# A change to a kernel

A Trainium2 kernel in raw Bass. Each change is traced through the code before it is run; then its result is given, and at the end why.

## The inputs

From the reference program:

~~~python
D_MODEL = 2048
BATCH = 1
SEQ = 256
DEPTH = 1
HEAD_DIM = 128
HEADS = 4
GROUP_W = HEADS * HEAD_DIM
D_MIX = 4 * GROUP_W
N_SOFTMAX_HEADS = 2 * HEADS
MLSTM_CHUNK = 64
MLSTM_CONV = 4
MOBA_BLOCK = 256
MOBA_TOPK = 3
MOBA_QC = 16
RET_CHUNK = 128
NSA_CMP_LEN = 32
NSA_CMP_STRIDE = 16
NSA_SEL_BLOCK = 64
NSA_SEL_TOPN = 4
NSA_WINDOW = 512
NSA_QC = 32
WIN_QBLOCK = 128
N_GROUPS = 4
EXPERTS_PER_GROUP = 8
N_EXPERTS = N_GROUPS * EXPERTS_PER_GROUP
TOP_K_IN_GROUP = 2
D_EXPERT = 512
MOE_BLOCK = 128
NORM_EPS = 1e-6
NEG = -1e30
BIG = 1e9
D_IN = sum(w for _, w in IN_LAYOUT)
kernel_name = 'hybrid_mlstm_moba_retnet_nsa_hmoe'
_drawn_inputs = setup_inputs
def setup_inputs(seed: int = 0) -> dict:
    key = jax.random.key(seed)
    keys = iter(jax.random.split(key, 40))
    def nrm(shape, scale):
        return jax.random.normal(next(keys), shape, jnp.float32) * scale
    L, D, H, DH = DEPTH, D_MODEL, HEADS, HEAD_DIM
    f_bias = jnp.linspace(3.0, 6.0, H, dtype=jnp.float32)[None, :] + nrm((L, H), 0.1)
    return {
        'x': nrm((BATCH, SEQ, D), 1.0),
        'c': nrm((BATCH, D), 1.0),
        'norm1_g': 1.0 + nrm((L, D), 0.02),
        'norm2_g': 1.0 + nrm((L, D), 0.02),
        'ada_w': nrm((L, D, 6 * D), 0.5 * D ** -0.5),
        'ada_b': nrm((L, 6 * D), 0.01),
        'w_in': nrm((L, D, D_IN), D ** -0.5),
        'mlstm_gate_b': jnp.stack([nrm((L, H), 0.1), f_bias], axis=1),
        'mlstm_conv_w': nrm((L, MLSTM_CONV, 2 * GROUP_W), MLSTM_CONV ** -0.5),
        'mlstm_out_g': 1.0 + nrm((L, DH), 0.02),
        'moba_qk_g': 1.0 + nrm((L, 2, DH), 0.02),
        'ret_out_g': 1.0 + nrm((L, DH), 0.02),
        'nsa_q_g': 1.0 + nrm((L, DH), 0.02),
        'nsa_k_g': 1.0 + nrm((L, 3, DH), 0.02),
        'nsa_cmp_pos': nrm((L, 2, NSA_CMP_LEN, DH), 0.02),
        'nsa_cmp_w1': nrm((L, 2, NSA_CMP_LEN * DH, DH), (NSA_CMP_LEN * DH) ** -0.5),
        'nsa_cmp_w2': nrm((L, 2, DH, DH), DH ** -0.5),
        'w_out': nrm((L, D_MIX, D), D_MIX ** -0.5),
        'router_g_w': nrm((L, D, N_GROUPS), D ** -0.5),
        'router_g_b': nrm((L, N_GROUPS), 0.01),
        'router_e_w': nrm((L, D, N_EXPERTS), D ** -0.5),
        'router_e_b': nrm((L, N_EXPERTS), 0.01),
        'exp_w1': nrm((L, N_EXPERTS, D, D_EXPERT), D ** -0.5),
        'exp_w3': nrm((L, N_EXPERTS, D, D_EXPERT), D ** -0.5),
        'exp_w2': nrm((L, N_EXPERTS, D_EXPERT, D), D_EXPERT ** -0.5),
    }
def setup_inputs(seed=0):
    import zlib
    import numpy as np
    out = dict(_drawn_inputs(seed))
    spreads = {}
    factors = {'norm1_g': 7.024,
     'norm2_g': 5.386,
     'ada_b': 5.35,
     'mlstm_out_g': 8.0,
     'moba_qk_g': 8.0,
     'ret_out_g': 8.0,
     'nsa_q_g': 8.0,
     'nsa_k_g': 8.0,
     'nsa_cmp_pos': 8.0,
     'router_g_b': 8.0,
     'router_e_b': 8.0}
    for name, (base, spread) in spreads.items():
        noise = np.random.default_rng([zlib.crc32(name.encode()), seed]).standard_normal(out[name].shape)
        drawn = base * np.exp(spread * noise) if base else spread * noise
        out[name] = jnp.asarray(drawn.astype(out[name].dtype))
    for name, factor in factors.items():
        out[name] = (out[name] * factor).astype(out[name].dtype)
    return out
~~~

## The kernel

This version passes the check below. Parts that the changes do not touch are left out, as marked.

~~~python
from contextlib import ExitStack
import numpy as np
import concourse.bass as bass
from concourse import mybir
F32 = mybir.dt.float32
I32 = mybir.dt.int32
ALU = mybir.AluOpType
ACT = mybir.ActivationFunctionType
AX = mybir.AxisListType.X
P = 128
D = 2048
T = 256
TT = T // P
KT = D // P
H = 4
DH = 128
GW = H * DH
NE = 32
NG = 4
EPG = NE // NG
DE = 512
N_CMP = T // 16 - 1
CMP_LEN = 32
EPS = 1e-6
NEG = -1e30
QSCALE = float(DH) ** -0.5
LAYOUT = (('m_q', GW), ('m_k', GW), ('m_v', GW), ('m_o', GW), ('m_i', H), ('m_f', H),
# ... lines 28 to 30 left out
COL = {}
# ... lines 32 to 35 left out
NX = 2 * H + 3 * H
N_COLS = 88 + 64 + 64 + 2
CONST = {}
# ... lines 39 to 44 left out
NCONST = _o
N_FIRST = CONST['alibi'][0]
N_EARLY = CONST['decay'][0]
N_PAIRED = 8
ADA_LATER = [16, 12, 17, 13, 18, 14, 19, 15, 8, 9, 10, 11, 20, 21, 22, 23]
N_ADA = N_PAIRED + len(ADA_LATER)
ADA_LAST = N_ADA - 1
N_SUMMED = N_ADA - 4
EARLY_COLS = 2 * 3 * GW
EARLY = ('n_kc', 'n_vc', 'n_q')
ORDER = [('extras', 0), ('blocks', 0), ('ada', 8),
         ('chunk', 'n_ks'), ('gates', 0), ('cmp_hid', 0), ('norm', 'n_q'), ('ada', 9),
         ('chunk', 'n_vs'), ('cmp_out', 0), ('turn', 'n_q'), ('norm', 'n_ks'), ('ada', 10),
         ('chunk', 'n_kw'), ('cmp_kT', 0), ('cmp_scores', 0), ('turn', 'n_ks'), ('ada', 11),
         ('chunk', 'n_vw'), ('cmp_pT', 0), ('cmp_pv', 0), ('scores', 'slc'), ('norm', 'n_kw'), ('ada', 12),
         ('chunk', 'm_q'), ('turn', 'n_kw'), ('turn_p', 'slc'), ('ada', 13), ('conv', 'm_q'),
         ('chunk', 'm_k'), ('pv', 'slc'), ('ada', 14), ('conv', 'm_k'),
         ('chunk', 'm_v'), ('scores', 'win'), ('ada', 15),
         ('chunk', 'm_o'), ('turn_p', 'win'), ('pv', 'win'), ('ada', 16),
         ('chunk', 'b_v'), ('m_decay', 0), ('ada', 17),
         ('chunk', 'r_v'), ('turn_y', 'n'), ('m_scores', 0), ('ada', 18),
         ('chunk', 'b_q'), ('ada', 19), ('m_pv', 0), ('norm', 'b_q'),
         ('chunk', 'b_k'), ('ada', 20), ('turn', 'b_q'), ('turn_y', 'm'), ('norm', 'b_k'),
         ('chunk', 'r_q'), ('ada', 21), ('turn', 'b_k'), ('scores', 'moba'),
         ('chunk', 'r_k'), ('ada', 22), ('turn_p', 'moba'),
         ('chunk', 'r_g'), ('pv', 'moba'), ('r_scores', 0), ('turn_y', 'b'), ('r_pv', 0), ('turn_y', 'r')]
def place_sums(order):
    placed, waiting = [], []
    for step, arg in order:
        placed.append((step, arg))
        if step == 'ada':
            waiting.append(arg)
        elif step == 'chunk':
            placed += [('ada_sum', n) for n in waiting if n < N_SUMMED]
            waiting = []
    assert not waiting
    return placed
ORDER = place_sums(ORDER)
CHUNKS = list(EARLY) + [a for s, a in ORDER if s == 'chunk']
NORMS = [a for s, a in ORDER if s == 'norm']
MIXED = 'nmbr'
MIX_Y = {'m': 0, 'b': 1, 'r': 2, 'n': 3}
def part_of(n):
    return ADA_LATER[n - N_PAIRED] // 4, ADA_LATER[n - N_PAIRED] % 4
def weight_stream():
    items = []
    for n in range(N_PAIRED):
        items += [('ada', n, 0), ('ada', n, 1)]
    for step, arg in ORDER:
        if step in ('chunk', 'ada', 'cmp_hid'):
            items += [('cmp' if step == 'cmp_hid' else step, arg, 0), ('cmp' if step == 'cmp_hid' else step, arg, 1)]
    for n in range(D // 512):
        items += [('wout', n, 0), ('wout', n, 1)]
        if n == 0:
            items += [('ada', ADA_LAST, 0), ('ada', ADA_LAST, 1)]
    return items
STREAM = weight_stream()
RING = 5
HALF = 8 * 512
PER_GROUP = 24
EXPERT_BASE = len(STREAM)
def by_vector(item):
    return item[0] == 'ada' and (item[1] >= N_PAIRED or item[2] == 0)
def halves_used(i):
    v = sum(by_vector(STREAM[j]) for j in range(i))
    return i - v, v
FIRST_FILLS = [len(range(i, EXPERT_BASE, RING)) for i in range(RING)]
SLOT_OF = [*range(9), *range(8), *range(6), 8]
EXPERT_SLOTS = 9
PE_BASE = halves_used(EXPERT_BASE)[0]
SEMAPHORES = (
# ... lines 116 to 134 left out
def constants():
    c = np.zeros((P, NCONST), np.float32)
    def put(name, a):
        o, w = CONST[name]
        c[:, o:o + w] = np.asarray(a, np.float32).reshape(P, w)
# ... lines 140 to 145 left out
    put('iota', np.tile(np.arange(1, 33), (P, 1)))
# ... lines 147 to 160 left out
def build_program(nc, a, out):
    with ExitStack() as ctx:
        def sb(name, cols, dt=F32):
            return ctx.enter_context(nc.sbuf_tensor(name, [P, cols], dt))
        def psum(name, cols):
            return ctx.enter_context(nc.psum_tensor(name, [P, cols], F32))
# ... lines 167 to 175 left out
        PPY = sb("PPY", HALF)
        PA, PB, yb = PPY[:, 0:1536], PPY[:, 1536:3072], PPY[:, 3072:4096]
# ... lines 178 to 198 left out
        W = psum("W", 2048)
        M = psum("M", 1536)
        A = psum("A", 512)
# ... lines 202 to 204 left out
        YT = buf_x[:].rearrange("p (k t) -> p k t", k=KT)
        negmask = Z[:, 5120:5376]
        def const(name):
            o, w = CONST[name]
            return consts[:, o:o + w]
# ... lines 210 to 212 left out
        def slot(i):
            return Z[:, i * 1024:(i + 1) * 1024]
# ... lines 215 to 222 left out
        def heads(ap):
            return ap.rearrange("p (h t) -> p h t", h=H)
        def tth(ap):
            return ap.rearrange("p (a d) -> p a d", d=DH)
        CA_C, CA_N1, CA_N2, CA_CONV, CA_G = 0, 16, 32, 48, 80
        GAIN = {'m': CA_G, 'b_q': CA_G + 1, 'b_k': CA_G + 2, 'r': CA_G + 3, 'n_q': CA_G + 4,
                'cmp': CA_G + 5, 'n_ks': CA_G + 6, 'n_kw': CA_G + 7}
        used = [0]
        def sm(n):
            o = used[0]
            used[0] += n
            assert used[0] <= 512
            return small[:, o:o + n]
# ... lines 236 to 251 left out
        sem = {name: ctx.enter_context(nc.semaphore(name)) for name in SEMAPHORES}
        slot_full = [sem[f"slot_full{s}"] for s in range(RING)]
        half_used = sem["half_used"]
        def chunk_no(name):
            return CHUNKS.index(name) + 1
        def item_done(eng, kind, arg):
            if arg in EARLY:
                eng.wait_ge(sem["early_used"], N_PAIRED)
            else:
                eng.wait_ge(half_used, halves_used(STREAM.index((kind, arg, 1)) + 1)[0])
        def chunk_psum(name):
            n = CHUNKS.index(name)
            if n == 2:
                return M[:, 0:1024]
            o = 1024 * ((n if n < 2 else n - 1) % 2)
            return W[:, o:o + 1024]
        def kview(ap):
            return ap.rearrange("(k p) n -> p k n", p=P)
        h2T = Z[:, 0:4096].rearrange("p (k t) -> p k t", k=KT)
        XT = g1b[:].rearrange("p (k j) -> p k j", k=KT)
# ... lines 272 to 274 left out
        GT = tmp[:, 512:768]
# ... lines 276 to 288 left out
        def expert_arrives(eng, it, j):
            place, full, before = expert_ring[SLOT_OF[j]]
            eng.wait_ge(full, 16 * SLOT_OF.count(SLOT_OF[j]) * it + 16 * (before + SLOT_OF[:j + 1].count(SLOT_OF[j])))
            return place
        def halves_since(j):
            return next(d for d in range(1, PER_GROUP + 1) if SLOT_OF[(j - d) % PER_GROUP] == SLOT_OF[j])
        def load_rounds(eng):
            eng.wait_ge(sem["rounds_ready"], 1)
            return eng.value_load(cnt_i[0:1, 0:1], min_val=1, max_val=T // 32)
        block = ctx.enter_context(nc.Block())
        @block.sync
        def _(sp):
            def early_rows(n):
                if n >= 2:
                    sp.wait_ge(sem["early_used"], n - 1)
                sp.dma_start(early[n % 2], a['early'][n]).then_inc(sem[f"early_full{n % 2}"], 16)
# ... lines 305 to 317 left out
            def expert_half(g, j):
                q, part, hf = j // 6, j % 6 // 2, j % 2
                place, full, _ = expert_ring[SLOT_OF[j]]
                w = a[('exp_w1', 'exp_w3', 'exp_w2')[part]]
                sp.dma_start(place, w[4 * g + q, hf]).then_inc(full, 16)
            for j in range(PER_GROUP):
                if j == 0:
                    sp.wait_ge(sem["y_ready"], MIXED.index("r") + 1)
                elif j == 2:
                    sp.wait_ge(sem["y_turned"], MIXED.index("r") + 1)
                elif 3 <= j < 8:
                    sp.wait_ge(half_used, PE_BASE - RING + j - 2)
# ... lines 330 to 346 left out
        def _(pool):
            pool.memset(minus_half, -0.5).then_inc(sem["exponent_ready"], 1)
            pool.wait_ge(sem["exponent_ready"], 1)
            def rsqrt(v):
                return pool.tensor_tensor(v, v, minus_half[0:v.shape[0], 0:v.shape[1]], ALU.pow)
# ... lines 352 to 361 left out
            for step, arg in ORDER:
# ... lines 363 to 365 left out
                elif step == 'norm':
                    pool.wait_ge(sem["norm_ms"], NORMS.index(arg) + 1)
                    rsqrt(rst).then_inc(sem["norm_rstd"], 1)
                elif step in ('m_pv', 'r_pv'):
# ... lines 370 to 397 left out
        def _(pe):
            half = [0]
            def half_arrives():
                i = half[0]
                pe.wait_ge(slot_full[i % RING], 16 * (i // RING + 1))
                return ring[i % RING]
            def half_done(ins):
                ins.then_inc(half_used, 1)
                half[0] += 1
            def turn_x():
                for b in range(4):
                    if b == 0:
                        pe.wait_ge(sem["xhat_ready1"], 2)
                    if b >= 2:
                        pe.wait_ge(sem["xT_copied1"], b - 1)
                    for k in range(4):
                        for tt in range(TT):
                            o = (b % 2) * 1024 + k * T + tt * P
                            ins = pe.transpose(W[:, o:o + P], xs[:, tt, (4 * b + k) * P:(4 * b + k + 1) * P], ident)
                    ins.then_inc(sem["xT_turned1"], 1)
            def ada_products(n):
                if n == 0:
                    pe.wait_ge(sem["csil_ready"], 1)
                else:
                    pe.wait_ge(sem["ada_combined"], n)
                half[0] += 1
                w = half_arrives()
                for k in range(8):
                    j = k % 4
                    ins = pe.matmul(A[32 * j:32 * j + 32, :], csil[:, 32 * k:32 * k + 32],
                                    w[:, 512 * k:512 * k + 512], start=(k < 4), stop=(k >= 4))
                half_done(ins)
            def ada_combine(n):
                if n < N_PAIRED:
                    pe.wait_ge(sem["ada_added"], n + 1)
                else:
                    pe.wait_ge(sem["ada_half_used"], N_PAIRED + 2 * (n - N_PAIRED + 1))
                    pe.wait_ge(sem["ada_combined"], n)
                part = ada_s[n % 2]
                if n >= N_PAIRED and part_of(n)[0] == 2:
                    pe.matmul(A[:], ones, part[:], start=True, stop=True).then_inc(sem["ada_summed"], 1)
                else:
                    for b in range(4):
                        ins = pe.matmul(A[:, b:b + 1], part[:, b * P:(b + 1) * P], ones[:, 0:1], start=True, stop=True)
                    ins.then_inc(sem["ada_summed"], 1)
            def early_turned(name, n, w, first):
                dst = chunk_psum(name)
                for h in range(H):
                    for k in range(2):
                        kk = 2 * n + k
                        ins = pe.matmul(dst[:, h * T:h * T + T], w[:, first + 512 * k + h * P:first + 512 * k + h * P + P],
                                        hT[:, kk, :], start=(kk == 0 and h % 2 == 0), stop=(kk == KT - 1),
                                        skip_group_check=True)
                return ins
            def early_plain(name, n, k, w, first):
                dst = chunk_psum(name)
                for tt in range(TT):
                    kk = 2 * n + k
                    ins = pe.matmul(dst[:, tt * 512:tt * 512 + 512], hT[:, kk, tt * P:tt * P + P],
                                    w[:, first + 512 * k:first + 512 * k + 512], start=(kk == 0), stop=(kk == KT - 1))
                return ins
            def chunk_half(name, hf):
                n = CHUNKS.index(name)
                if hf == 0:
                    pe.wait_ge(sem["chunk_copied"], {3: 1, 4: 2}.get(n, n - 1))
                dst = chunk_psum(name)
                w = half_arrives()
                if name in ('m_q', 'm_k', 'r_q', 'r_k'):
                    for h in range(H):
                        for k in range(8):
                            kk = 8 * hf + k
                            ins = pe.matmul(dst[:, h * T:h * T + T],
                                            w[:, 512 * k + h * P:512 * k + h * P + P], hT[:, kk, :],
                                            start=(kk == 0 and h % 2 == 0), stop=(kk == KT - 1),
                                            skip_group_check=True)
                else:
                    for k in range(8):
                        for tt in range(TT):
                            kk = 8 * hf + k
                            ins = pe.matmul(dst[:, tt * 512:tt * 512 + 512], hT[:, kk, tt * P:tt * P + P],
                                            w[:, 512 * k:512 * k + 512], start=(kk == 0), stop=(kk == KT - 1))
                half_done(ins)
            def turn8(src):
                for h in range(H):
                    for tt in range(TT):
                        ins = pe.transpose(M[:, h * T + tt * P:h * T + tt * P + P],
                                           src[:, tt * 512 + h * DH:tt * 512 + h * DH + DH], ident)
                return ins
# ... lines 486 to 488 left out
            for n in range(N_PAIRED):
# ... lines 490 to 493 left out
                if n > 0:
                    early_plain('n_q', n - 1, 1, early[(n - 1) % 2], 2048).then_inc(sem["early_used"], 1)
                else:
                    pe.wait_ge(sem["xT_copied1"], 4)
                pe.wait_ge(sem[f"early_full{n % 2}"], 16 * (n // 2 + 1))
                pe.wait_ge(sem["h_ready"], n + 1)
                early_turned('n_kc', n, early[n % 2], 0)
                early_turned('n_vc', n, early[n % 2], 1024).then_inc(sem["early_turned"], 1)
            early_plain('n_q', N_PAIRED - 1, 0, early[1], 2048)
            early_plain('n_q', N_PAIRED - 1, 1, early[1], 2048).then_inc(sem["early_used"], 1)
            for step, arg in ORDER:
                if step == 'ada':
                    half[0] += 2
                elif step == 'ada_sum':
                    ada_combine(arg)
                elif step == 'chunk':
                    chunk_half(arg, 0)
                    chunk_half(arg, 1)
                elif step == 'extras':
                    pe.wait_ge(sem["misc_loaded"], 16 * 2)
                    for k in range(KT):
                        j = k % 4
                        ins = pe.matmul(M[32 * j:32 * j + 32, 1024:1024 + T], wx[:, 32 * k:32 * k + 32], hT[:, k, :],
                                        start=(k < 4), stop=(k >= KT - 4))
# ... lines 518 to 520 left out
                    pe.wait_ge(sem["chunk_copied"], 3)
# ... lines 522 to 577 left out
                elif step == 'turn':
# ... lines 579 to 589 left out
                    else:
                        pe.wait_ge(sem["yT_ready"], MIXED.index("m") + 1)
                    turn8(zslot[arg]).then_inc(sem["turned"], 1)
                elif step == 'scores':
                    n_att += 1
                    qn, kn = {'slc': ('n_q', 'n_ks'), 'win': ('n_q', 'n_kw'), 'moba': ('b_q', 'b_k')}[arg]
                    pe.wait_ge(sem["turned_ready"], {'slc': 2, 'win': 3, 'moba': 5}[arg])
                    if arg == 'slc':
                        pe.wait_ge(sem["cmp_y"], 1)
# ... lines 599 to 614 left out
                elif step == 'pv':
                    v = zslot[{'slc': 'n_vs', 'win': 'n_vw', 'moba': 'b_v'}[arg]]
                    pe.wait_ge(sem["chunk_copied"], chunk_no({'slc': 'n_vs', 'win': 'n_vw', 'moba': 'b_v'}[arg]))
                    pe.wait_ge(sem["pT_ready"], n_att)
                    for h in range(H):
# ... lines 620 to 639 left out
                elif step in ('m_scores', 'r_scores'):
# ... lines 641 to 643 left out
                    else:
                        pe.wait_ge(sem["chunk_copied"], chunk_no('r_k'))
                    if who == 'm':
                        pe.wait_ge(sem["yT_ready"], MIXED.index("n") + 1)
                    else:
                        pe.wait_ge(sem["y_ready"], MIXED.index("b") + 1)
                    qT, kT = heads(tslot[who + '_q']), heads(tslot[who + '_k'])
                    for h in range(H):
                        pe.matmul(M[:, h * T:h * T + T], kT[:, h, 0:P], qT[:, h, :], start=True, stop=True)
                        ins = pe.matmul(M[:, 1024 + h * P:1024 + h * P + P], kT[:, h, P:T], qT[:, h, P:T],
                                        start=True, stop=True)
                    ins.then_inc(sem[f"{who}_scores_done"], 1)
                elif step in ('m_pv', 'r_pv'):
                    who = step[0]
                    v = zslot[who + '_v']
                    pe.wait_ge(sem[f"{who}_p_ready"], 1)
                    pe.wait_ge(sem["chunk_copied"], chunk_no(who + '_v'))
                    if who == 'r':
                        pe.wait_ge(sem["yT_ready"], MIXED.index("b") + 1)
                    for h in range(H):
                        d = slice(h * DH, h * DH + DH)
                        o1 = M[:, 512 + h * DH:512 + h * DH + DH]
                        p0, p01, p11 = (PB[:, h * T:h * T + P], PB[:, h * T + P:h * T + T],
                                        PB[:, 1024 + h * P:1024 + h * P + P])
                        v0, v1 = v[:, d], v[:, 512 + h * DH:512 + h * DH + DH]
                        pe.matmul(M[:, d], p0, v0, start=True, stop=True)
                        pe.matmul(o1, p01, v0, start=True, stop=False)
                        ins = pe.matmul(o1, p11, v1, start=False, stop=True)
                        if who == 'm':
                            pe.matmul(M[:, 1024 + h:1025 + h], p0, ones[:, 0:1], start=True, stop=True)
                            pe.matmul(M[:, 1028 + h:1029 + h], p01, ones[:, 0:1], start=True, stop=False)
                            ins = pe.matmul(M[:, 1028 + h:1029 + h], p11, ones[:, 0:1], start=False, stop=True)
                    ins.then_inc(sem[f"{who}_pv_done"], 1)
                elif (step, arg) == ('turn_y', 'r'):
                    pass
                elif step == 'turn_y':
                    pe.wait_ge(sem["y_ready"], MIXED.index(arg) + 1)
                    if arg == 'n':
                        pe.wait_ge(sem["m_cols_read"], 1)
                        pe.wait_ge(sem["m_args_ready"], 1)
                    elif arg == 'm':
                        pe.wait_ge(sem["turned_ready"], 4)
                    elif arg == 'b':
                        pe.wait_ge(sem["r_p_ready"], 1)
                    turn8(yb).then_inc(sem["y_turned"], 1)
            def turn_x1(n, tiles):
                pe.wait_ge(sem["x1_ready"], n + 1)
                if tiles[0] % 4 == 0 and n > 0:
                    pe.wait_ge(sem["xT_copied2"], n)
                for k in tiles:
                    for tt in range(TT):
                        o = k % 4 * T + tt * P
                        ins = pe.transpose(M[:, o:o + P], x1[:, tt, k * P:k * P + P], ident)
                ins.then_inc(sem["xT_turned2"], 1)
            def router_wide(n):
                pe.wait_ge(sem["xT_copied2"], n + 1)
                if n == 0:
                    pe.wait_ge(sem["ada_combined"], N_SUMMED)
                    pe.wait_ge(sem["wr_ready"], 1)
                for k in range(4 * n, 4 * n + 4):
                    o = k % 2 * 64
                    ins = pe.matmul(A[o:o + 64, 0:T], wr[:, 64 * k:64 * k + 64], h2T[:, k, :],
                                    start=(k < 2), stop=(k >= 10))
                return ins
            def router_by_token(n, tiles):
                pe.wait_ge(sem["xT_copied2"], n + 1)
                for k in tiles:
                    for tt in range(TT):
                        ins = pe.matmul(M[:, 1024 + 64 * tt:1060 + 64 * tt], h2T[:, k, tt * P:tt * P + P],
                                        wr[:, 64 * k:64 * k + 36], start=False, stop=(k == KT - 1), skip_group_check=True)
                return ins
            for m in MIXED[0:3]:
                pe.wait_ge(sem["yT_ready"], MIXED.index(m) + 1)
            for n in range(D // 512):
                o = (n % 2) * 1024
                if n < 2:
                    pe.wait_ge(sem["chunk_copied"], len(CHUNKS) - 1 + n)
                else:
                    pe.wait_ge(sem["x1_ready"], n - 1)
                if n == 3:
                    w0 = half_arrives()
# ... lines 725 to 727 left out
                    for c in range(2):
# ... lines 729 to 735 left out
                        if c == 0:
                            ins.then_inc(sem["wout_part"], 1)
                            turn_x1(2, range(8, 12))
                            router_wide(1)
                        else:
                            ins.then_inc(half_used, 2)
                    continue
                for hf in range(2):
                    if (n, hf) == (0, 1):
                        pe.wait_ge(sem["y_ready"], MIXED.index("r") + 1)
                        turn8(yb).then_inc(sem["y_turned"], 1)
                        pe.wait_ge(sem["yT_ready"], MIXED.index("r") + 1)
                    w = half_arrives()
                    for k in range(8):
                        for tt in range(TT):
                            kk = 8 * hf + k
                            ins = pe.matmul(W[:, o + tt * 512:o + tt * 512 + 512], YT[:, kk, tt * P:tt * P + P],
                                            w[:, 512 * k:512 * k + 512], start=(kk == 0), stop=(kk == KT - 1))
                    half_done(ins)
                if n == 0:
                    half[0] += 2
                    pe.wait_ge(sem["shift_products"], 1)
                    pe.matmul(M[:, 1024:1060], ones, s36, start=True, stop=True).then_inc(sem["shift_logits"], 1)
                else:
                    turn_x1(n - 1, range(4 * n - 4, 4 * n))
                    if n > 1:
# ... lines 762 to 784 left out
            def gather():
                for b in range(2):
                    for k in range(8 * b, 8 * b + 8):
                        for tt in range(TT):
                            ins = pe.matmul(W[:, k * P:k * P + P], xs[:, tt, k * P:k * P + P],
                                            tmp[:, 128 * tt:128 * tt + 128], start=(tt == 0), stop=(tt == 1))
                    ins.then_inc(sem["gathered"], 1)
            def scatter(n):
                pe.wait_ge(sem["gt_ready"], n + 1)
                pe.wait_ge(sem["y_copied"], 16 * n + 16)
                for tt in range(TT):
                    if tt == 1:
                        pe.wait_ge(sem["y_added"], 2 * n + 1)
                    for b in range(4):
                        ins = pe.matmul(W[:, 512 * b:512 * b + 512], GT[:, tt * P:tt * P + P],
                                        ysb[:, 512 * b:512 * b + 512], start=True, stop=True)
                    ins.then_inc(sem["scattered"], 1)
# ... lines 802 to 807 left out
            with pe.Fori(0, rounds) as r:
                with pe.Fori(0, NE // 4) as g:
                    it = 8 * r + g
                    for q in range(4):
# ... lines 812 to 815 left out
                        for w13 in range(2):
                            for hf in range(2):
                                if (q, w13) == (0, 0):
                                    pe.wait_ge(sem["xt_act" if hf == 0 else "xt_dve"], it + 1)
                                w = expert_arrives(pe, it, 6 * q + 2 * w13 + hf)
                                for k in range(8):
# ... lines 822 to 857 left out
        def _(act):
# ... lines 859 to 880 left out
                act.activation(zslot[name], chunk_psum(name), ACT.Copy).then_inc(sem["chunk_copied"], 1)
            act.wait_ge(sem["gains_ready"], 1)
            n_turn = n_att = 0
            for step, arg in ORDER:
                if step == 'chunk':
# ... lines 886 to 900 left out
                    elif arg == 'r_g':
                        act.wait_ge(sem["y_ready"], MIXED.index("m") + 1)
                    if arg in ('m_q', 'm_k'):
                        dst, src = padv[:, int(arg == 'm_k'), :, 3:T + 3], heads(chunk_psum(arg))
                    else:
                        dst, src = zslot[arg], chunk_psum(arg)
                    act.activation(dst, src, ACT.Copy).then_inc(sem["chunk_copied"], 1)
                    if arg in ('m_o', 'r_g'):
                        act.wait_ge(sem["chunk_copied"], chunk_no(arg))
# ... lines 910 to 968 left out
                elif step == 'turn_y':
                    act.wait_ge(sem["y_turned"], MIXED.index(arg) + 1)
                    g = MIX_Y[arg]
                    kw = dict(scale=cols_a[:, GAIN[arg]:GAIN[arg] + 1]) if arg in 'mr' else {}
                    act.activation(buf_x[:, g * 1024:(g + 1) * 1024], M[:, 0:1024], ACT.Copy,
                            **kw).then_inc(sem["yT_ready"], 1)
            junk = (ada_s[0][:], gat[:, 0:512])
            def square_sums(n, d):
                act.wait_ge(sem["x1_ready"], n + 1)
                if n > 0:
                    act.wait_ge(sem["x1_squared"], n)
                for tt in range(TT):
                    ins = act.activation(junk[tt][:, 0:d.stop - d.start], x1[:, tt, d], ACT.Square,
                                         accum_out=ssp[:, 5 * tt + n:5 * tt + n + 1])
                ins.then_inc(sem["x1_squared"], 1)
            def keep_turned(n, k0, k1):
                act.wait_ge(sem["xT_turned2"], n + 1)
                o = k0 % 4 * T
                act.activation(Z[:, k0 * T:k1 * T], M[:, o:o + (k1 - k0) * T], ACT.Copy).then_inc(sem["xT_copied2"], 1)
# ... lines 988 to 1005 left out
            def dress_tokens():
                for k in range(8):
                    ins = act.activation(XT[:, k, :], W[:, k * P:k * P + P], ACT.Identity,
                                         scale=gsc[:, KT + k:KT + k + 1],
                                         bias=modc[:, 3 * KT + k:3 * KT + k + 1])
                ins.then_inc(sem["xt_act"], 1)
# ... lines 1012 to 1029 left out
        def _(dve):
            chain = [0]
            def step_no():
                chain[0] += 1
                return chain[0]
            def tt_op(o, x, y, op):
                return dve.tensor_tensor(o, x, y, op)
            def mean_eps(dst, src, n):
                return dve.tensor_scalar(dst, src, 1.0 / n, EPS, ALU.mult, ALU.add)
            def half_one_plus(v):
                dve.tensor_scalar(v, v, 0.5, 0.5, ALU.mult, ALU.add).then_inc(sem["dve_step"], 1)
                dve.wait_ge(sem["dve_step"], step_no())
            def bc(v, n):
                return v.unsqueeze(2).to_broadcast([v.shape[0], v.shape[1], n])
# ... lines 1044 to 1054 left out
            def ada_finish(n):
# ... lines 1056 to 1064 left out
                if part == 3:
# ... lines 1066 to 1069 left out
                    dve.wait_ge(sem["dve_step"], step_no())
            def ada_rows(n, hf, last):
                i = STREAM.index(('ada', n, hf))
                dve.wait_ge(slot_full[i % RING], 16 * (i // RING + 1))
# ... lines 1074 to 1112 left out
            def ada_accumulate(n):
                for hf in range(2):
                    ada_rows(n, hf, N_PAIRED + 2 * (n - N_PAIRED) + hf + 1)
            def out_norm(who, hs):
# ... lines 1117 to 1119 left out
                dve.wait_ge(sem["dve_step"], step_no())
                mean_eps(rsy, ssy, DH).then_inc(sem[f"y_{who}_ms"], 1)
                dve.wait_ge(sem[f"gate_tanh_{who}"], 1)
                gv = zslot['m_o'] if who == 'm' else PA[:, 0:1024]
                half_one_plus(gv)
                if who == 'r':
                    tt_op(gv, gv, zslot['r_g'], ALU.mult).then_inc(sem["dve_step"], 1)
                    dve.wait_ge(sem["dve_step"], step_no())
                dve.wait_ge(sem[f"y_{who}_rstd"], 1)
                tt_op(tth(hs), tth(hs), bc(rsy, DH), ALU.mult).then_inc(sem["dve_step"], 1)
                dve.wait_ge(sem["dve_step"], step_no())
                tt_op(yb, hs, gv, ALU.mult).then_inc(sem["y_ready"], 1)
            sgv = sgn[:].rearrange("p (a n) -> p a n", a=TT)
            n_att = 0
            for step, arg in ORDER:
                if step == 'ada':
                    ada_accumulate(arg)
                elif step == 'ada_sum':
# ... lines 1138 to 1173 left out
                        dve.wait_ge(sem["chunk_copied"], chunk_no(('n_kc', 'n_vc')[w]))
# ... lines 1175 to 1235 left out
                elif step == 'cmp_pv':
                    dve.wait_ge(sem["cmp_pv_done"], 1)
                    tt_op(tth(yb), tth(M[:, 0:1024]), bc(cf, DH), ALU.mult).then_inc(sem["cmp_y"], 1)
                elif step == 'norm':
                    z = zslot[arg]
                    dve.wait_ge(sem["chunk_copied"], chunk_no(arg))
# ... lines 1242 to 1245 left out
                    mean_eps(rst, ss, DH).then_inc(sem["norm_ms"], 1)
                    dve.wait_ge(sem["norm_rstd"], NORMS.index(arg) + 1)
                    tt_op(tth(z), tth(z), bc(rst, DH), ALU.mult).then_inc(sem["normed"], 1)
                elif step == 'scores':
# ... lines 1250 to 1263 left out
                elif step == 'pv':
# ... lines 1265 to 1267 left out
                    if arg != 'moba':
                        br = {'slc': 1, 'win': 2}[arg]
                        f2 = fac.rearrange("p (a h) -> p a h", a=TT)
                        tt_op(f2, f2, sgv[:, :, br * H:br * H + H], ALU.mult).then_inc(sem["dve_step"], 1)
                        dve.wait_ge(sem["dve_step"], step_no())
                    dve.wait_ge(sem["o_done"], n_att)
                    if arg == 'moba':
                        tt_op(tth(yb), tth(M[:, 0:1024]), bc(fac, DH), ALU.mult).then_inc(sem["y_ready"], 1)
                    else:
                        tt_op(tth(tmp[:, 0:1024]), tth(M[:, 0:1024]), bc(fac, DH),
# ... lines 1278 to 1280 left out
                        if arg == 'win':
                            ins.then_inc(sem["y_ready"], 1)
                            dve.tensor_copy(hsel[0:H, :].rearrange("p (h t) -> p h t", h=H),
                                            bc(ident[0:H, 0:H], P)).then_inc(sem["hsel_ready"], 1)
# ... lines 1285 to 1295 left out
                    dve.wait_ge(sem["chunk_copied"], chunk_no(arg))
# ... lines 1297 to 1346 left out
                elif step == 'r_scores':
# ... lines 1348 to 1350 left out
                    tt_op(heads(PB[:, 1024:1536]), heads(M[:, 1024:1536]), decay[:, :, 0:P],
                            ALU.mult).then_inc(sem["r_p_ready"], 1)
                elif step == 'r_pv':
                    dve.wait_ge(sem["r_pv_done"], 1)
                    hs = tmp[:, 1024:2048]
                    dve.tensor_copy(hs, M[:, 0:1024]).then_inc(sem["r_o_read"], 1)
                    dve.wait_ge(sem["r_o_read"], 1)
                    out_norm('r', hs)
            dve.wait_ge(sem["router_loaded"], 32)
            dve.wait_ge(sem["y_ready"], MIXED.index("r") + 1)
            wr3 = wr.rearrange("p (k n) -> p k n", k=KT)
            tt_op(tmp[:, 0:KT * 36].rearrange("p (k n) -> p k n", k=KT), wr3[:, :, 0:36],
# ... lines 1363 to 1368 left out
            dve.wait_ge(sem["shift_products"], 1)
            def residual(n, w_ap, d):
                if n > 0:
                    dve.wait_ge(sem["x1_ready"], n)
                width = d.stop - d.start
                t3 = tmp[:, 0:TT * width].rearrange("p (a d) -> p a d", a=TT)
                tt_op(t3, w_ap.rearrange("p (a d) -> p a d", a=TT), g1b[:, d].unsqueeze(1).to_broadcast([P, TT, width]),
                      ALU.mult).then_inc(sem["dve_step"], 1)
                dve.wait_ge(sem["dve_step"], step_no())
                tt_op(x1[:, :, d], x1[:, :, d], t3, ALU.add).then_inc(sem["x1_ready"], 1)
            for n in range(3):
                item_done(dve, 'wout', n)
                o = (n % 2) * 1024
                residual(n, W[:, o:o + 1024], slice(512 * n, 512 * n + 512))
                if n == 0:
                    dve.wait_ge(sem["shift_logits"], 1)
                    tt_op(rb[:], M[:, 1024:1060], rb[:], ALU.add).then_inc(sem["shift_read"], 1)
                    ada_accumulate(ADA_LAST)
            dve.tensor_scalar(jdesc, const('iota'), -1.0, 33.0, ALU.mult, ALU.add)
            dve.wait_ge(sem["wout_part"], 1)
            residual(3, W[:, 1024:1536], slice(1536, 1792))
            item_done(dve, 'wout', 3)
            residual(4, W[:, 1536:2048], slice(1792, 2048))
            dve.wait_ge(sem["x1_squared"], 5)
            dve.tensor_reduce(ssx, ssp.rearrange("p (a n) -> p a n", a=TT), AX, ALU.add).then_inc(sem["dve_step"], 1)
            dve.wait_ge(sem["dve_step"], step_no())
            mean_eps(rsx, ssx, D).then_inc(sem["x1_ms"], 1)
            L = lg.rearrange("p (a n) -> p a n", a=TT)
            Lg, Le = L[:, :, 0:NG], L[:, :, NG:36].rearrange("p a (g j) -> p a g j", g=NG)
# ... lines 1398 to 1442 left out
            def column(v, g):
                return v[:, :, bass.ds(4 * g, 4)].unsqueeze(3).to_broadcast([P, TT, 4, 32])
# ... lines 1445 to 1474 left out
            def dress_tokens():
                for k in range(8, KT):
                    ins = dve.tensor_scalar(XT[:, k, :], W[:, k * P:k * P + P], gsc[:, KT + k:KT + k + 1],
                                            modc[:, 3 * KT + k:3 * KT + k + 1], ALU.mult, ALU.add)
                ins.then_inc(sem["xt_dve"], 1)
# ... lines 1480 to 1489 left out
            def add_scattered(n):
                for tt in range(TT):
                    dve.wait_ge(sem["scattered"], 2 * n + tt + 1)
                    tt_op(x1[:, tt, :], W[:], x1[:, tt, :], ALU.add).then_inc(sem["y_added"], 1)
            rounds = load_rounds(dve)
            dve.wait_ge(sem["g2_ready"], 1)
            LINKS = 1 + 4
# ... lines 1497 to 1500 left out
                    def loop_step_no():
                        count[0] += 1
                        return LINKS * it + count[0]
# ... lines 1504 to 1526 left out
            for b in range(4):
# ... lines 1528 to 1530 left out
                dve.wait_ge(sem["scattered"], 16 * rounds + (2 * b + 2))
                tt_op(x1[:, 1, d], M[:, d] if b < 3 else A[:], x1[:, 1, d], ALU.add).then_inc(sem["out_ready"], 1)
AS_GIVEN = ('x', 'ada_b')
EXPERTS = ('exp_w1', 'exp_w3', 'exp_w2')
def rows_by_partition(w, n):
    return np.asarray(w).reshape(n, P, -1).transpose(1, 0, 2).reshape(P, -1)
def stream_half(inputs, kind, arg, hf):
    rows = slice(1024 * hf, 1024 * hf + 1024)
    if kind == 'ada' and arg < N_PAIRED:
        w = np.asarray(inputs['ada_w'][0, rows])
        return rows_by_partition(np.concatenate([w[:, D + 256 * arg:D + 256 * arg + 256],
                                                 w[:, 256 * arg:256 * arg + 256]], 1), 8)
    if kind == 'ada':
        o = 512 * ADA_LATER[arg - N_PAIRED]
        return rows_by_partition(inputs['ada_w'][0, rows, o:o + 512], 8)
    if kind == 'chunk':
        return rows_by_partition(inputs['w_in'][0, rows, COL[arg]:COL[arg] + GW], 8)
    if kind == 'cmp':
        return rows_by_partition(inputs['nsa_cmp_w1'][0, hf], CMP_LEN)
    return rows_by_partition(inputs['w_out'][0, rows, 512 * arg:512 * arg + 512], 8)
def early_rows_of(inputs, n):
    tiles = slice(256 * n, 256 * n + 256)
    return np.concatenate([rows_by_partition(inputs['w_in'][0, tiles, COL[c]:COL[c] + GW], 2) for c in EARLY], 1)
def columns(inputs):
    def by_column(v):
        return np.asarray(v, np.float32).reshape(-1, P).T
    ada_b = np.asarray(inputs['ada_b'][0]).reshape(6, D)
    out = [by_column(inputs[n]) for n in ('c', 'norm1_g', 'norm2_g', 'mlstm_conv_w', 'mlstm_out_g', 'moba_qk_g',
                                          'ret_out_g', 'nsa_q_g', 'nsa_k_g')]
    out += [by_column(ada_b[i]) for i in (1, 0, 4, 3)] + [by_column(inputs['nsa_cmp_pos'])]
    gate_b = np.zeros((P, 2), np.float32)
    gate_b[0:H] = np.asarray(inputs['mlstm_gate_b'][0]).T
    out = np.concatenate(out + [gate_b], 1)
    assert out.shape == (P, N_COLS)
    return np.ascontiguousarray(out)
def packed_experts(w):
    w = np.asarray(w)[0].reshape(NE, 2, -1, P, w.shape[-1])
    return np.ascontiguousarray(w.transpose(0, 1, 3, 2, 4)).reshape(NE, 2, P, HALF)
def kernel(**inputs):
# ... lines 1570 to 1593 left out
    aps = {n[3:]: nc.dram_tensor(n, v.shape, F32, kind="ExternalInput").ap() for n, v in arrays.items()}
    out = nc.dram_tensor("out", (1, T, D), F32, kind="ExternalOutput").ap()
# ... lines 1596 to 1598 left out
~~~

## The check

Each version is built for the chip and then run in the instruction-level simulator with its race detector on. The run must end, and the outputs must be finite and agree with the reference within bounds. A version can fail by a data race, a semaphore race, a deadlock, NaN or inf, wrong values, a read of memory that it has not written, or a refusal by the build. The simulator fills memory that was never written with NaN and refuses most reads of bytes that still belong to an earlier tile.

## Change 1, to the kernel above

~~~diff
--- before.py
+++ after.py
@@ -54,20 +54,23 @@
 EARLY = ('n_kc', 'n_vc', 'n_q')
 ORDER = [('extras', 0), ('blocks', 0), ('ada', 8),
          ('chunk', 'n_ks'), ('gates', 0), ('cmp_hid', 0), ('norm', 'n_q'), ('ada', 9),
-         ('chunk', 'n_vs'), ('cmp_out', 0), ('turn', 'n_q'), ('norm', 'n_ks'), ('ada', 10),
-         ('chunk', 'n_kw'), ('cmp_kT', 0), ('cmp_scores', 0), ('turn', 'n_ks'), ('ada', 11),
-         ('chunk', 'n_vw'), ('cmp_pT', 0), ('cmp_pv', 0), ('scores', 'slc'), ('norm', 'n_kw'), ('ada', 12),
-         ('chunk', 'm_q'), ('turn', 'n_kw'), ('turn_p', 'slc'), ('ada', 13), ('conv', 'm_q'),
-         ('chunk', 'm_k'), ('pv', 'slc'), ('ada', 14), ('conv', 'm_k'),
-         ('chunk', 'm_v'), ('scores', 'win'), ('ada', 15),
-         ('chunk', 'm_o'), ('turn_p', 'win'), ('pv', 'win'), ('ada', 16),
-         ('chunk', 'b_v'), ('m_decay', 0), ('ada', 17),
-         ('chunk', 'r_v'), ('turn_y', 'n'), ('m_scores', 0), ('ada', 18),
-         ('chunk', 'b_q'), ('ada', 19), ('m_pv', 0), ('norm', 'b_q'),
-         ('chunk', 'b_k'), ('ada', 20), ('turn', 'b_q'), ('turn_y', 'm'), ('norm', 'b_k'),
-         ('chunk', 'r_q'), ('ada', 21), ('turn', 'b_k'), ('scores', 'moba'),
-         ('chunk', 'r_k'), ('ada', 22), ('turn_p', 'moba'),
-         ('chunk', 'r_g'), ('pv', 'moba'), ('r_scores', 0), ('turn_y', 'b'), ('r_pv', 0), ('turn_y', 'r')]
+         ('chunk', 'n_vs'), ('cmp_out', 0), ('norm', 'n_ks'), ('ada', 10), ('turn', 'n_q'),
+         ('chunk', 'n_kw'), ('cmp_kT', 0), ('ada', 11), ('cmp_scores', 0),
+         ('chunk', 'n_vw'), ('turn', 'n_ks'), ('norm', 'n_kw'), ('ada', 12), ('cmp_pT', 0),
+         ('chunk', 'm_q'), ('cmp_pv', 0), ('ada', 13), ('scores', 'slc'), ('conv', 'm_q'),
+         ('chunk', 'm_k'), ('turn', 'n_kw'), ('ada', 14), ('turn_p', 'slc'), ('conv', 'm_k'),
+         ('chunk', 'm_v'), ('pv', 'slc'), ('ada', 15), ('scores', 'win'),
+         ('chunk', 'm_o'), ('turn_p', 'win'), ('ada', 16), ('pv', 'win'),
+         ('chunk', 'b_v'), ('m_decay', 0), ('ada', 17), ('turn_y', 'n'),
+         ('chunk', 'r_v'), ('m_scores', 0), ('ada', 18),
+         ('chunk', 'b_q'), ('norm', 'b_q'), ('m_pv', 0), ('ada', 19), ('turn', 'b_q'),
+         ('chunk', 'b_k'), ('turn_y', 'm'), ('norm', 'b_k'), ('ada', 20), ('turn', 'b_k'),
+         ('chunk', 'r_q'), ('scores', 'moba'), ('ada', 21), ('turn_p', 'moba'),
+         ('chunk', 'r_k'), ('pv', 'moba'), ('ada', 22), ('r_scores', 0),
+         ('chunk', 'r_g'), ('r_pv', 0), ('turn_y', 'b'), ('turn_y', 'r')]
+BETWEEN_HALVES = (('turn', 'n_q'), ('cmp_scores', 0), ('cmp_pT', 0), ('scores', 'slc'), ('turn_p', 'slc'),
+                  ('scores', 'win'), ('pv', 'win'), ('turn_y', 'n'), ('turn', 'b_q'), ('turn', 'b_k'),
+                  ('turn_p', 'moba'), ('r_scores', 0))
 def place_sums(order):
     placed, waiting = [], []
     for step, arg in order:
@@ -80,10 +83,23 @@
     assert not waiting
     return placed
 ORDER = place_sums(ORDER)
+def order_of_pe():
+    placed, waiting = [], []
+    for step, arg in ORDER:
+        if (step, arg) in BETWEEN_HALVES:
+            waiting.append((step, arg))
+        elif step == 'chunk':
+            placed += [('first_half', arg), *waiting, ('second_half', arg)]
+            waiting = []
+        else:
+            assert not waiting or step == 'conv'
+            placed.append((step, arg))
+    return placed
+PE_ORDER = order_of_pe()
 CHUNKS = list(EARLY) + [a for s, a in ORDER if s == 'chunk']
 NORMS = [a for s, a in ORDER if s == 'norm']
 MIXED = 'nmbr'
-MIX_Y = {'m': 0, 'b': 1, 'r': 2, 'n': 3}
+MIX_Y = {'m': 0, 'n': 1, 'b': 2, 'r': 3}
 def part_of(n):
     return ADA_LATER[n - N_PAIRED] // 4, ADA_LATER[n - N_PAIRED] % 4
 def weight_stream():
@@ -501,13 +517,14 @@
                 early_turned('n_vc', n, early[n % 2], 1024).then_inc(sem["early_turned"], 1)
             early_plain('n_q', N_PAIRED - 1, 0, early[1], 2048)
             early_plain('n_q', N_PAIRED - 1, 1, early[1], 2048).then_inc(sem["early_used"], 1)
-            for step, arg in ORDER:
+            for step, arg in PE_ORDER:
                 if step == 'ada':
                     half[0] += 2
                 elif step == 'ada_sum':
                     ada_combine(arg)
-                elif step == 'chunk':
+                elif step == 'first_half':
                     chunk_half(arg, 0)
+                elif step == 'second_half':
                     chunk_half(arg, 1)
                 elif step == 'extras':
                     pe.wait_ge(sem["misc_loaded"], 16 * 2)
@@ -658,8 +675,6 @@
                     v = zslot[who + '_v']
                     pe.wait_ge(sem[f"{who}_p_ready"], 1)
                     pe.wait_ge(sem["chunk_copied"], chunk_no(who + '_v'))
-                    if who == 'r':
-                        pe.wait_ge(sem["yT_ready"], MIXED.index("b") + 1)
                     for h in range(H):
                         d = slice(h * DH, h * DH + DH)
                         o1 = M[:, 512 + h * DH:512 + h * DH + DH]
@@ -674,7 +689,7 @@
                             pe.matmul(M[:, 1028 + h:1029 + h], p01, ones[:, 0:1], start=True, stop=False)
                             ins = pe.matmul(M[:, 1028 + h:1029 + h], p11, ones[:, 0:1], start=False, stop=True)
                     ins.then_inc(sem[f"{who}_pv_done"], 1)
-                elif (step, arg) == ('turn_y', 'r'):
+                elif step == 'turn_y' and arg in 'br':
                     pass
                 elif step == 'turn_y':
                     pe.wait_ge(sem["y_ready"], MIXED.index(arg) + 1)
@@ -683,8 +698,6 @@
                         pe.wait_ge(sem["m_args_ready"], 1)
                     elif arg == 'm':
                         pe.wait_ge(sem["turned_ready"], 4)
-                    elif arg == 'b':
-                        pe.wait_ge(sem["r_p_ready"], 1)
                     turn8(yb).then_inc(sem["y_turned"], 1)
             def turn_x1(n, tiles):
                 pe.wait_ge(sem["x1_ready"], n + 1)
@@ -712,7 +725,7 @@
                         ins = pe.matmul(M[:, 1024 + 64 * tt:1060 + 64 * tt], h2T[:, k, tt * P:tt * P + P],
                                         wr[:, 64 * k:64 * k + 36], start=False, stop=(k == KT - 1), skip_group_check=True)
                 return ins
-            for m in MIXED[0:3]:
+            for m in MIXED[0:2]:
                 pe.wait_ge(sem["yT_ready"], MIXED.index(m) + 1)
             for n in range(D // 512):
                 o = (n % 2) * 1024
@@ -743,10 +756,16 @@
                 for hf in range(2):
                     if (n, hf) == (0, 1):
                         pe.wait_ge(sem["y_ready"], MIXED.index("r") + 1)
+                        pe.wait_ge(sem["yT_ready"], MIXED.index("b") + 1)
                         turn8(yb).then_inc(sem["y_turned"], 1)
-                        pe.wait_ge(sem["yT_ready"], MIXED.index("r") + 1)
                     w = half_arrives()
                     for k in range(8):
+                        if (n, hf, k) == (0, 0, 4):
+                            pe.wait_ge(sem["y_ready"], MIXED.index("b") + 1)
+                            pe.wait_ge(sem["r_o_read"], 1)
+                            turn8(yb).then_inc(sem["y_turned"], 1)
+                        elif (n, hf, k) == (0, 1, 4):
+                            pe.wait_ge(sem["yT_ready"], MIXED.index("r") + 1)
                         for tt in range(TT):
                             kk = 8 * hf + k
                             ins = pe.matmul(W[:, o + tt * 512:o + tt * 512 + 512], YT[:, kk, tt * P:tt * P + P],
@@ -1128,6 +1147,8 @@
                 dve.wait_ge(sem[f"y_{who}_rstd"], 1)
                 tt_op(tth(hs), tth(hs), bc(rsy, DH), ALU.mult).then_inc(sem["dve_step"], 1)
                 dve.wait_ge(sem["dve_step"], step_no())
+                if who == 'r':
+                    dve.wait_ge(sem["y_turned"], MIXED.index("b") + 1)
                 tt_op(yb, hs, gv, ALU.mult).then_inc(sem["y_ready"], 1)
             sgv = sgn[:].rearrange("p (a n) -> p a n", a=TT)
             n_att = 0
@@ -1547,7 +1568,9 @@
         return rows_by_partition(inputs['w_in'][0, rows, COL[arg]:COL[arg] + GW], 8)
     if kind == 'cmp':
         return rows_by_partition(inputs['nsa_cmp_w1'][0, hf], CMP_LEN)
-    return rows_by_partition(inputs['w_out'][0, rows, 512 * arg:512 * arg + 512], 8)
+    w = np.concatenate([inputs['w_out'][0, GW * i:GW * i + GW, 512 * arg:512 * arg + 512]
+                        for i in (('m', 'b', 'r', 'n').index(m) for m in MIX_Y)], 0)
+    return rows_by_partition(w[rows], 8)
 def early_rows_of(inputs, n):
     tiles = slice(256 * n, 256 * n + 256)
     return np.concatenate([rows_by_partition(inputs['w_in'][0, tiles, COL[c]:COL[c] + GW], 2) for c in EARLY], 1)
~~~

### Trace

1. The hunks in order.
 - `ORDER` is reshuffled, and `BETWEEN_HALVES` is new.
 - `order_of_pe` builds `PE_ORDER`. It splits each chunk into two halves and puts the listed steps between them.
 - `MIX_Y` becomes m0, n1, b2, r3, which moves the `buf_x` regions.
 - The PE loop runs `PE_ORDER`.
 - `r_pv` drops its `yT_ready` wait.
 - `turn_y` skips b as well as r, and b's `r_p_ready` wait goes.
 - `MIXED[0:3]` becomes `[0:2]`.
 - The wout loop turns b at (0,0,4) and r at (0,1), with waits on `y_ready`, `r_o_read` and `yT_ready`.
 - `out_norm` for r waits `y_turned` >= 3.
 - The w_out rows are regrouped on the host.

2. Does the assertion in `order_of_pe` hold? After each listed step comes a chunk, or a `conv` and then a chunk. `turn n_q` precedes n_kw, `cmp_scores` precedes n_vw, `scores slc` then `conv m_q` precede m_k, and `turn_p slc` then `conv m_k` precede m_v. `r_scores` precedes r_g. `place_sums` inserts `ada_sum` only after a chunk, when `waiting` is empty. The last listed step is flushed by r_g. The assertion holds.

3. Does the weight stream still match PE's `half` counter? The order of chunk, ada and cmp_hid is unchanged: n_ks, cmp_hid, ada 9, n_vs, ada 10, and so on. PE adds 2 at `ada` and 1 per half, and no `ada` falls between a first and a second half. With RING = 5, a first half at index i needs index i-5 freed. In the steady pattern X0, X1, a0, a1, Y0 that is the preceding ada's second half, which Vector frees one interval earlier. The second half needs X0, which PE freed. The ring makes no cycle.

4. Can a step between halves wait on its own chunk? Take b_k. PE runs the first half, then `turn b_q`, which depends on `norm b_q`. Vector does that norm after `chunk_copied` for b_q, earlier in `ORDER`. ACT does the turn before it copies b_k, and PE's second half follows. For r_g, `r_scores` waits for the r_k copy and for `y_ready` of b; both precede r_g in `ORDER`. For r_v, `turn_y n` sits between the halves and `m_scores` after them, waiting `yT_ready` >= 1, which ACT raises before the r_v copy. Each step precedes its chunk on ACT and Vector too, so these printed waits can be met.

5. Does M lose a guard? From turn n_q to r_scores the order of M users on PE is turn n_q, cmp_kT, cmp_scores, turn n_ks, cmp_pT, cmp_pv, scores slc, turn n_kw, turn_p, pv slc, scores win, turn_p, pv win, m_decay, turn_y n, m_scores, m_pv, turn b_q, turn_y m, turn b_k, scores moba, turn_p, pv moba, r_scores. The earlier version has the same sequence, so printed waits such as `turned_ready` >= 4 for m still name the previous user. Chunk halves accumulate in W, and the printed steps placed between write M's other banks, so an open group keeps its `has_written` bits; the Trainium skill gives the clearing region as one bank by quadrant.

6. The new tail: after `r_scores`, PE runs `r_pv` directly. Its wait `r_p_ready` >= 1 comes from the Vector multiply that reads M 1024:1536, last in Vector's strict FIFO, so M is read before `r_pv` writes 0:1024. The dropped `yT_ready` wait guarded a b turn that now comes later. That turn at (0,0,4) waits `y_ready` >= 3 and `r_o_read` >= 1; the latter is raised by `dve.tensor_copy(hs, M[:, 0:1024])`. M is guarded.

7. Is there a cycle through `yb`? Vector writes b's `yb` in `pv moba`, then copies hs, and in `out_norm('r')` waits `y_turned` >= 3. PE supplies that at (0,0,4), which needs `yT_ready` of n and m, the first wout half, and `chunk_copied` >= len(CHUNKS)-1. None of these needs r's output. ACT has no work at `r_pv` and goes on to `turn_y b`. PE at (0,1) waits `y_ready` >= 4 and `yT_ready` >= 3, turns r into M, and waits `yT_ready` >= 4 at k = 4. The order n1, m2, b3, r4 holds for every counter. The sync engine's `y_turned` >= 4 still means that `yb` has been read.

8. Do the wout products read written YT groups? Region g covers kk 4g to 4g+3. Half 0 k 0-3 reads m, and k 4-7 reads n (waited by `MIXED[0:2]`). Half 1 k 0-3 reads b after `yT_ready` >= 3, and k 4-7 reads r after >= 4. On the host, indices into ('m','b','r','n') taken in `MIX_Y` order m, n, b, r concatenate 512-row blocks, and `rows` cuts 1024 per half. Activation rows and weight rows agree. The transposes in the middle of a W accumulation write M banks only.

9. Does the `buf_x` move hit live data? `turn_y n` now writes columns 1024:2048 instead of 3072:4096, before `m_scores` reads `tslot['m_q']` and `tslot['m_k']`. Where those slots lie is in lines left out. If one aliased region 1 this would give wrong values; the printed lines show only `YT` on `buf_x`. It stays open.

10. Moved norms: `norm n_kw` now runs before `cmp_pT`, and `norm b_q` before `m_pv`. The printed part touches `zslot`, `ss` and `rst`. The Pool `rsqrt` follows the same order, and NORMS is unchanged. The squares' scratch is in lines left out. In the earlier order a norm already ran between `scores slc` and `turn_p slc`, which speaks against scratch in that step's probabilities but says nothing certain about cmp or m.

11. ACT's chunk copies have left-out waits for reused slots, and `pv slc` now follows m_v instead of m_k. The printed r_g wait, `y_ready` >= 2, is raised in Vector's m_pv step, well before r_g. The others cannot be checked.

12. Weighing: the ring, M order, `yb` handshake, YT groups and weight rows all close on printed lines. The riskiest new access is r's write of `yb` against b's delayed turn, closed by `dve.wait_ge(sem["y_turned"], MIXED.index("b") + 1)`. What remains is unseen aliasing, which could show as wrong values or as a race. A pass is forecast.

Verdict before the run: it passes the check (chance of passing: 66 in 100).

### Result

The version failed with a data race.

~~~text
PsumBankConflict: PSUM bank conflict (core 0): PE WRITE(W) and the earlier Activation READ(W) both use PSUM bank 0, partitions 0-31, and nothing orders them: the earlier instruction is Activation instruction #77 and engine PE is only synchronized with Activation instructions through #76.
Prior Instruction I-3172 : ACT Activation wait:S[y_ready]>=2 out=[dt.float32@Zpad_set+4096:[[12312, 128], [1, 1024]]] in=[dt.float32@W_set:[[2048, 128], [1, 1024]], 0, 1, 0] func=ActivationFunctionType.Copy  update:S[chunk_copied]++1
Current Instruction I-1944 :  PE Matmult wait:S[slot_full3]>=256 out=[dt.float32@W_set:[[2048, 128], [1, 512]]] in=[dt.float32@ring3_set:[[4096, 128], [1, 512]], dt.float32@buf_x_set:[[4096, 128], [1, 128]]] start_tensor_calc=True stop_tensor_calc=False tile_size=(128, 128) tile_position=(0, 0) 
~~~

## Trying a fix

The prior line is ACT's copy of r_g: `y_ready` >= 2, reading 1024 columns of W and raising `chunk_copied`. The current line is PE's first wout product, 512 columns into W bank 0. `CHUNKS` has 3 + 15 names. r_g has index 17, so `chunk_psum` gives offset 1024 * (16 % 2) = 0; r_k has index 16 and offset 1024. At n = 0 PE waits only for `len(CHUNKS) - 1` = 17, the r_k copy, yet writes W[:, 0:1024]. Formerly `MIXED[0:3]` also waited for b's `yT_ready`, which ACT raises after the r_g copy. Change 1's `MIXED[0:2]` removed that cover. The repair can supply count 18 before the first product. Restoring the b wait would deadlock, since PE turns b inside that loop, so the chunk wait is the place.

~~~diff
--- before.py
+++ after.py
@@ -731,5 +731,5 @@
                 o = (n % 2) * 1024
                 if n < 2:
-                    pe.wait_ge(sem["chunk_copied"], len(CHUNKS) - 1 + n)
+                    pe.wait_ge(sem["chunk_copied"], len(CHUNKS))
                 else:
                     pe.wait_ge(sem["x1_ready"], n - 1)
~~~

Count 18 is raised by the r_g copy itself, so PE's write to bank 0 follows ACT's read; n = 1 already waited for 18. That copy needs r_g's second half and `y_ready` >= 2, both earlier than wout, so no cycle arises. The run had already reached wout, with no race reported at `turn_y n`. Left-out readers in the tail, such as the sigmoid gate or the expert loads, remain the risk. Chance of passing: 85 in 100.

The patched version passed the check.

The run confirms that count 18 orders the first projection behind ACT's read; the patched version was not run on a chip. The patch cures the fault. The overlap of projection 0 with the `r_g` copy that it takes away was the race itself, since both use `W[:, 0:1024]`. Swapping the W halves in the projection loop and in the matching `residual` reads, with count 17 kept for projection 0, might allow a safe overlap, but part of that loop is left out. "`MIXED[0:2]` removed that cover" is half the fact: the wait dropped from `r_pv` gave it too.

## Why change 1 failed

The rule comes from the Trainium skill's PSUM page: two engines in one bank and quadrant must be ordered. Before the change two waits for b's `yT_ready` protected these lines, one in `r_pv` and one ahead of the projections. On a chip an overlap raises `PSUM_COLLISION` and corrupts the read, and `start` could overwrite `r_g` uncopied. How often that happens was not run.

The trace in hindsight. No step checked W across the end of `ORDER`. Step 6 took the dropped `yT_ready` wait and closed it for M alone: "M is guarded." It also says that PE runs `r_pv` directly after `r_scores`; in `PE_ORDER` the second half of `r_g`, which completes `W[:, 0:1024]`, runs between them. Step 8 read `MIXED[0:2]` only as a guard on the YT groups. Step 7 quoted `chunk_copied` >= len(CHUNKS)-1 as a possible cycle and never asked which chunk 17 covers. The assumption was that a removed `yT_ready` wait protected only what its name suggests. It also stood for what ACT had done before.

Step 12 therefore named the wrong riskiest access, since the `yb` handshake does close. The aliasing left open in step 9 is untouched by the repair: the patched version keeps the same `buf_x` move, and it passed.

To carry over. When a change drops a wait on another engine's semaphore, list every earlier access by that engine, read or write, which the wait also covered, and recount the remaining thresholds against the memory that is accessed next.
